# A change to a kernel

A Trainium2 kernel in raw Bass. Each change is traced through the code before it is run; then its result is given, and at the end why.

## The inputs

From the reference program:

~~~python
D_MODEL = 1024
BATCH = 1
SEQ = 1024
DEPTH = 1
DEC_BATCH = 1
DEC_SEQ = 32
PAST_LEN = 256
CHUNK = 64
N_META = 16
HEAD_DIM = 64
A_HEADS = 8
A_KV_HEADS = 2
A_GROUP = A_HEADS // A_KV_HEADS
A_WINDOW = 128
A_WIN_CHUNKS = A_WINDOW // CHUNK
B_HEADS = 8
SB_BLOCK = 128
ROPE_THETA = 10000.0
N_GROUPS = 4
EXPERTS_PER_GROUP = 8
N_EXPERTS = N_GROUPS * EXPERTS_PER_GROUP
TOP_K = 2
D_EXPERT = 512
MOE_BLOCK = 128
LN_EPS = 1e-5
NEG_INF = -1e30
ALPHA = (2 * DEPTH) ** 0.25
BETA_INIT = (8 * DEPTH) ** -0.25
A_Q = A_HEADS * HEAD_DIM
A_KV = A_KV_HEADS * HEAD_DIM
B_W = B_HEADS * HEAD_DIM
OFF_QA = 0
OFF_KA = OFF_QA + A_Q
OFF_VA = OFF_KA + A_KV
OFF_QB = OFF_VA + A_KV
OFF_KB = OFF_QB + B_W
OFF_VB = OFF_KB + B_W
OFF_GA = OFF_VB + B_W
OFF_GB = OFF_GA + D_MODEL
IN_W = OFF_GB + D_MODEL
kernel_name = 'hybrid_swa_sink_stickbreak_hmoe_stream'
~~~

The reference program's inputs, by name, type and shape:

~~~text
x_prompt: float32 [1, 1024, 1024]
x_sample: float32 [1, 32, 1024]
cache_a_k: float32 [1, 1, 128, 2, 64]
cache_a_v: float32 [1, 1, 128, 2, 64]
cache_b_k: float32 [1, 1, 256, 8, 64]
cache_b_v: float32 [1, 1, 256, 8, 64]
meta_tokens: float32 [16, 1024]
w_in: float32 [1, 1024, 4352]
attn_sinks: float32 [1, 8]
w_oa: float32 [1, 512, 1024]
w_ob: float32 [1, 512, 1024]
w_out: float32 [1, 1024, 1024]
ln1_g: float32 [1, 1024]
ln1_b: float32 [1, 1024]
w_router_group: float32 [1, 1024, 4]
b_router_group: float32 [1, 4]
w_router_expert: float32 [1, 1024, 32]
b_router_expert: float32 [1, 32]
w_gate: float32 [1, 32, 1024, 512]
w_up: float32 [1, 32, 1024, 512]
w_down: float32 [1, 32, 512, 1024]
ln2_g: float32 [1, 1024]
ln2_b: float32 [1, 1024]
~~~

## The kernel

This version passes the check below. Parts that the changes do not touch are left out, as marked.

~~~python
from contextlib import ExitStack
import concourse.bass as bass
from concourse import mybir
ALU = mybir.AluOpType
ACT = mybir.ActivationFunctionType
AX = mybir.AxisListType
F32 = mybir.dt.float32
F32R = mybir.dt.float32r
I32 = mybir.dt.int32
U32 = mybir.dt.uint32
P = 128
D = 1024
SEQ, DEC, META, PAST = 1024, 32, 16, 256
TOK = SEQ + DEC + META
LIVE = SEQ + DEC
SAM, MET = SEQ, SEQ + DEC
KD = D // P
HD = 64
NH = 8
PAIRS = NH // 2
NT = SEQ // P
AWIN = 128
NE, NG, EPG = 32, 4, 8
DE = 512
MAXBLK = NE + 2 * LIVE // P
# ... lines 26 to 30 left out
C_QA, C_KA, C_VA, C_QB, C_KB, C_VB = 0, 4, 5, 6, 10, 14
NCH = 18
NROPE = C_VA
TCUT = (0, 358, 716, 1072)
TW = LIVE // 3
BAND = META + 2 * P
AKEYS = DEC + AWIN + META
NUA = NT * PAIRS
# ... lines 39 to 45 left out
Z_A, TURN_A, OUT_A, FILL = 3, 1, 0, 5
# ... lines 47 to 52 left out
UNITS = [(p, i, lo, hi) for p in range(PAIRS) for i in range(NT) for lo, hi in PIECES[i]]
NUNIT = len(UNITS)
UPP = NUNIT // PAIRS
BW = META + 3 * P
SKEYS = META + PAST + DEC
def width(n):
    return SKEYS if n == NUNIT else P * (UNITS[n][3] - UNITS[n][2]) + (META if UNITS[n][2] == 0 else 0)
def opens(n):
# ... lines 61 to 74 stand in the diff
GC = KD * DE
SILU_SET = "silu_and_others"
# ... lines 77 to 87 left out
def rows_of(t):
    return P if t < NT else DEC
def build(nc, io):
    with ExitStack() as ctx:
        def sem(name):
            return ctx.enter_context(nc.semaphore(name))
# ... lines 94 to 99 stand in the diff
                self.at = base
            def take(self, name, shape, dt=F32):
                n = 4
                for k in shape[1:]:
                    n *= k
                t = nc.alloc_sbuf_tensor_at(name, shape, dt, offset=self.at)
                self.at += (n + 31) // 32 * 32
                assert self.at <= limit, (name, self.at, limit)
                return t
            def split(self, name, shape):
                hi = self.take(name + "_hi", shape, F32R)
                raw = nc.alloc_sbuf_tensor_at(name + "_raw", shape, F32, offset=self.at)
                return raw, hi, self.take(name + "_lo", shape, F32R)
        ps = ctx.enter_context(nc.psum_tensor("ps", [P, 8, 512], F32))
        keep = Region((nc.sbuf_base + 31) // 32 * 32)
        const = keep.take("const", [P, K_N])
        ident, ntri, nones, sup, ones, blkmask, rot = (const[:, k:k + P] for k in range(0, 7 * P, P))
# ... lines 117 to 124 left out
        xraw, xh, xl = r.split("xT", [P, KD, TOK])
        U = r.take("U", [P, NCH, TOK])
# ... lines 127 to 149 left out
        a_keys = Region(work - (NCH - C_KA) * TOK * 4)
        kh = a_keys.take("kh", [P, META + SEQ], F32R)
        kl = a_keys.take("kl", [P, META + SEQ], F32R)
        assert a_keys.at <= work - (NCH - C_QB) * TOK * 4
# ... lines 154 to 168 stand in the diff
        cv_b = nc.alloc_sbuf_tensor_at("cv_b", [P, 2, PAIRS * P], F32, offset=u_at(C_KB))
        ck_b = nc.alloc_sbuf_tensor_at("ck_b", [P, PAIRS, PAST], F32, offset=u_at(C_VB))
        oa_lo = nc.alloc_sbuf_tensor_at("oa_lo", [P, 4, TOK], F32R, offset=u_at(C_QA))
        ob_lo = nc.alloc_sbuf_tensor_at("ob_lo", [P, 4, TOK], F32R, offset=u_at(C_QB))
# ... lines 173 to 188 stand in the diff
        moe_small = r.at
        ms_hi = [r.take(f"ms_hi{n}", [P, KD, P], F32R) for n in range(2)]
        ms_lo = [r.take(f"ms_lo{n}", [P, KD, P], F32R) for n in range(2)]
        xn = [r.take(f"xn{n}", [P, D]) for n in range(2)]
        hT = r.take("hT", [P, KD, P])
        g1 = r.take("g1", [P, D])
# ... lines 195 to 200 left out
        b1 = r.take("b1", [P, D])
        g2 = r.take("g2", [P, D])
        b2 = r.take("b2", [P, D])
        wr = r.take("wr", [P, KD, NR])
        rbias = r.take("rbias", [P, NR])
# ... lines 206 to 256 left out
        on = [r.take(f"on{n}", [P, D]) for n in range(2)]
        sems = {}
        def s(name):
            if name not in sems:
# ... lines 261 to 267 stand in the diff
        def halves(t):
            return t.rearrange("p (a c) -> p a c", a=2)
        def as_f32(t):
            return t.bitcast(F32)
        @block.sync
        def _(sp):
# ... lines 274 to 286 left out
            for k in range(2, NCH):
                sp.wait_ge(s("u_mm"), 3 * (k - 1))
                sp.dma_start(wraw[k % 2][:], io["w_u"][CHUNKS[k]]).then_inc(s(f"w_in{k % 2}"), 16)
                if k == FIRST + 1:
                    sp.wait_ge(s("u_out"), 3)
                    sp.dma_start(io["vat"], U[:, C_VA, SEQ - AWIN:MET]).then_inc(s("a_stored"), 16)
                    sp.wait_ge(s("rope_done"), 3)
# ... lines 294 to 328 stand in the diff
                M = rows_of(t)
                sp.wait_ge(s("h_done"), t + 1)
                sp.dma_start(h_rows[P * t:P * t + M, :], hkeep[0:M, t, :]).then_inc(s("rows_out"), 16)
                if t + 2 < NTL:
                    M2 = rows_of(t + 2)
                    sp.dma_start(xn[t % 2][0:M2, :], io["x_nat"][P * (t + 2):P * (t + 2) + M2, :]
                                 ).then_inc(s(f"xn_in{t % 2}"), 16)
            def load_piece(e, n, q):
                c = slice(2 * PIECE * q, 2 * PIECE * q + 2 * PIECE)
                src = io["w_moe"][bass.ds(e, 1), n, :, c].rearrange("a p c -> (a p) c")
# ... lines 339 to 348 left out
            with sp.Fori(1, NE) as e:
# ... lines 350 to 362 stand in the diff
        @block.tensor
        def _(pe):
# ... lines 365 to 465 left out
            def a_values(n):
# ... lines 467 to 470 left out
                for t in range(nb + 1):
                    for g in range(2):
                        rows, x = slice(HD * g, HD * g + HD), pts[:, P * (2 * t + g):P * (2 * t + g) + P]
# ... lines 474 to 480 left out
            def as_values():
# ... lines 482 to 484 left out
                for k, v in enumerate((cv_a, van_m, van_s)):
                    for g in range(2):
                        rows = slice(HD * g, HD * g + HD)
# ... lines 488 to 510 left out
            def b_block(k):
                return ps[:, 4 + k // 4, P * (k % 4):P * (k % 4) + P]
            def b_scores(n):
# ... lines 514 to 520 stand in the diff
                    pe.wait_ge(s("b_vstaged"), 1)
                for q, k in ((qh, kh), (ql, kh), (qh, kl)):
                    for a in range(2):
                        rows = slice(HD * a, HD * a + HD)
# ... lines 525 to 532 left out
            def b_turn_values(p):
                pe.wait_ge(s("b_turned"), TURN_OF_V[p])
                for t in range(NT):
                    last = pe.transpose(b_block(t), U[:, C_VB + p, P * t:P * t + P], ident)
                last.then_inc(s("b_turn"), 1)
            def b_turn(n):
                p, i, lo, hi = UNITS[n]
                off = 0 if lo else META
                pe.wait_ge(s("b_w"), n + 1)
# ... lines 542 to 551 stand in the diff
                tile = NT * p + i
                pe.wait_ge(s("b_turned"), TURN_OF_W[n] + 1)
                if n % UPP == 0:
# ... lines 555 to 575 stand in the diff
                    rows = slice(HD * a, HD * a + HD)
                    for m in range(PAIRS):
                        o = ps[DEC * m:DEC * m + DEC, 2 * (n % 2) + a, :]
                        q = qs[rows, m, :]
# ... lines 580 to 588 left out
            def s_turn():
                n = NUNIT
# ... lines 591 to 597 stand in the diff
                    last = pe.transpose(b_block(4 * a + 3)[0:DEC, :], w[:, META + PAST:SKEYS], ident)
                last.then_inc(s("b_turn"), 1)
            def s_values():
                n = NUNIT
                pe.wait_ge(s("b_turned"), TURN_OF_W[n] + 1)
                pe.wait_ge(s("b_out"), NT * PAIRS)
                for a in range(2):
# ... lines 605 to 617 stand in the diff
            for n in range(NUNIT):
                if n + 2 < NUNIT and (n + 2) % UPP:
                    b_scores(n + 2)
# ... lines 621 to 666 stand in the diff
                if t:
                    pe.wait_ge(s("hT_out"), 2 * t)
                for k in range(KD):
                    last = pe.transpose(ps[:, 4 + k // 4, P * (k % 4):P * (k % 4) + M],
                                        hkeep[0:M, t, P * k:P * k + P], ident[0:M, 0:M])
                last.then_inc(s("hT_tr"), 1)
# ... lines 673 to 678 stand in the diff
                    last = pe.matmul(ps[0:M, 6, 0:NR], hT[:, k, 0:M], wr[:, k, :], start=k == 0, stop=k == KD - 1)
                last.then_inc(s("r_mm"), 1)
            def route_places(t):
                M = rows_of(t)
                pe.wait_ge(s("r_chosen"), t + 1)
                if t:
# ... lines 685 to 691 stand in the diff
                pe.wait_ge(s("ms_split"), t + 1)
                if t >= 2:
                    pe.wait_ge(s("r_added"), t - 1)
                for k in range(KD):
                    if t == 0:
                        pe.wait_ge(s("o_split"), k + 1)
                    elif k == 7:
                        turn_rows(t - 1)
                    for c in range(2):
                        o, cols = ps[0:M, 2 * n + c, :], slice(512 * c, 512 * c + 512)
# ... lines 702 to 771 left out
        def _(act):
# ... lines 773 to 836 left out
            def stage_kq(p):
                act.activation(kh[:, 0:META], U[:, C_KB + p, MET:TOK], ACT.Copy).then_inc(s("b_hikq"), 1)
                act.activation(kh[:, META:META + SEQ], U[:, C_KB + p, 0:SEQ], ACT.Copy).then_inc(s("b_hikq"), 1)
                act.activation(qh[:], U[:, C_QB + p, 0:SEQ], ACT.Copy, scale=SCALE).then_inc(s("b_hikq"), 1)
            def weigh(n):
                W, z = width(n), ps[:, 2 * (n % 2):2 * (n % 2) + 2, 0:width(n)]
                act.wait_ge(s("b_z"), n + 1)
# ... lines 844 to 867 stand in the diff
                           ).then_inc(s("b_vsmall_out"), 1)
            act.activation(vall_s[:].rearrange("p a c -> p (a c)"), ps[0:DEC, 7, :], ACT.Copy
# ... lines 870 to 923 stand in the diff
                    act.wait_ge(s("o_mm"), t - 1)
                act.activation(ms_hi[n][:, :, 0:M], mT[:, :, P * t:P * t + M], ACT.Copy).then_inc(s("ms_hi"), 1)
# ... lines 926 to 938 left out
            def route_exp(t):
# ... lines 940 to 942 left out
                               accum_out=col(M, 5, 0, 1)).then_inc(s("r_exp"), 1)
# ... lines 944 to 954 stand in the diff
                if t:
# ... lines 956 to 958 left out
                    route_exp(t - 1)
# ... lines 960 to 966 stand in the diff
                act.wait_ge(s("y_read"), 2 * done)
                act.dma_start(y_rows[bass.ds(P * (done - 1), P), :], yb[:]).then_inc(s("rows_out"), 16)
            def round_third(n, e, pieces=range(4)):
                for q in pieces:
                    if q % 2 == 0:
                        act.wait_ge(s(E_IN[n][q // 2]), E_IN_BEFORE[n][q // 2] + 16 * e + 16)
# ... lines 973 to 979 stand in the diff
                act.wait_ge(s("xb_tr"), b + 1)
                for c in range(2):
                    act.activation(xb_hi[:, 4 * c:4 * c + 4, :], ps[:, 2 + c, :].rearrange("p (k m) -> p k m", k=4),
                                   ACT.Copy).then_inc(s("xb_hi"), 1)
            def round_h(half, b):
                act.wait_ge(s("hb_tr"), 2 * b + (half + 1))
# ... lines 986 to 1036 left out
        def _(dve):
# ... lines 1038 to 1126 left out
                    dve.tensor_copy(U[:, C_QA + m, P * i:P * i + P], ps[:, OUT_A, 0:P]).then_inc(s("a_out"), 1)
# ... lines 1128 to 1149 left out
            def sticks(n):
                W, x = width(n), left[n % 2]
                dve.wait_ge(s("b_keep"), n + 1)
                if n >= 2:
                    dve.wait_ge(s("b_w"), n - 1)
                if not opens(n):
                    dve.wait_ge(s("b_scan"), 2 * n)
# ... lines 1157 to 1222 stand in the diff
            link(dve.memset(onehot[:], 0.0))
            def ms_rest(t):
                M, n = rows_of(t), t % 2
                dve.wait_ge(s("ms_hi"), t + 1)
                dve.tensor_tensor(ms_lo[n][:, :, 0:M], mT[:, :, P * t:P * t + M], as_f32(ms_hi[n][:, :, 0:M]),
                                  ALU.subtract).then_inc(s("ms_split"), 1)
# ... lines 1229 to 1282 left out
            def place(t):
# ... lines 1284 to 1286 left out
                link(dve.tensor_tensor(posx[0:M], onehot[0:M, t],
                                       ps[0:M, 7, 0:NE].rearrange("p (o e) -> p o e", o=1).to_broadcast([M, 2, NE]),
                                       ALU.mult))
                link(dve.tensor_reduce(loc[0:M, t, :], posx[0:M], AX.X, ALU.add))
                dve.scalar_tensor_tensor(out=vdest[0:M, t, :], in0=exk[0:M, t, :], scalar=float(VROWS),
                                         in1=loc[0:M, t, :], op0=ALU.mult, op1=ALU.add).then_inc(s("r_dest"), 1)
# ... lines 1293 to 1302 stand in the diff
                if t == 0:
                    dve.wait_ge(s("ln_in"), 16 * 6)
# ... lines 1305 to 1432 left out
        def _(pool):
            pool.wait_ge(s("rope_done"), 3 * NROPE)
            pool.tensor_copy(qas_s[:], U[:, C_QA:C_QA + 4, SAM:MET]).then_inc(s("as_staged"), 1)
            for i in range(NT):
                pool.wait_ge(s("a_qhi"), i + 1)
                pool.tensor_tensor(qal[i % 2][:], U[:, C_QA:C_QA + 4, P * i:P * i + P], as_f32(qah[i % 2][:]),
                                   ALU.subtract).then_inc(s("a_qlo"), 1)
            pool.wait_ge(s("a_out"), NUA + 1)
# ... lines 1441 to 1451 stand in the diff
                pool.tensor_tensor(v[:, 4:5], v[:, 2:3], const[0:M, K_HALF:K_HALF + 1], ALU.pow
                                   ).then_inc(s("rstd"), 1)
                pool.wait_ge(s("rstd"), 2 * n + 1)
                pool.tensor_tensor(v[:, 5:6], v[:, 3:4], v[:, 4:5], ALU.mult).then_inc(s("rstd"), 1)
# ... lines 1456 to 1542 left out
    cols = [np.eye(P), -1.0 * (i[:, None] >= i), -np.ones((P, P)), i[:, None] < i, np.ones((P, P)),
            np.where(i[:, None] >= i, NEG, 0.0), rot, band, smask.reshape(P, -1),
            np.broadcast_to(np.arange(MAXBLK + 1), (P, MAXBLK + 1)), P * np.arange(NTL)[None] + i[:, None],
            np.full((P, 1), -0.5)]
# ... lines 1547 to 1560 left out
    gates = NH * HD + 2 * P + 3 * NH * HD
# ... lines 1562 to 1572 left out
    d["w_mix"] = np.stack([tiles(ga), tiles(gb), np.concatenate([tiles(woa), tiles(a["w_ob"][0])], axis=2)], axis=1)
# ... lines 1574 to 1593 left out
    io = {k: nc.dram_tensor(k, v.shape, mybir.dt.from_np(v.dtype), kind="ExternalInput").ap()
          for k, v in arrays.items()}
    for k, shape in _OUTS.items():
        io[k] = nc.dram_tensor(k, shape, F32, kind="ExternalOutput").ap()
# ... lines 1598 to 1606 left out
~~~

## The check

Each version is built for the chip and then run in the instruction-level simulator with its race detector on. The run must end, and the outputs must be finite and agree with the reference within bounds. A version can fail by a data race, a semaphore race, a deadlock, NaN or inf, wrong values, a read of memory that it has not written, or a refusal by the build. The simulator fills memory that was never written with NaN and refuses most reads of bytes that still belong to an earlier tile.

## Change 1, to the kernel above

~~~diff
--- before.py
+++ after.py
@@ -61,14 +61,26 @@
     return n == NUNIT or UNITS[n][3] == UNITS[n][1] + 1
 def closes(n):
     return n == NUNIT or UNITS[n][2] == 0
+def refills(n):
+    return not opens(n) or (n >= 2 and not opens(n - 2))
 TURNS = [("v", 0)]
 for _n in range(NUNIT):
     TURNS.append(("w", _n))
-    if _n % UPP == UPP // 2 and _n < NUNIT - UPP:
-        TURNS.append(("v", _n // UPP + 1))
+    if _n and _n % UPP == 0:
+        TURNS.append(("v", _n // UPP))
 TURNS.append(("w", NUNIT))
 TURN_OF_W = {n: k for k, (what, n) in enumerate(TURNS) if what == "w"}
 TURN_OF_V = {p: k for k, (what, p) in enumerate(TURNS) if what == "v"}
+NGATE = 2 * KD
+NTHIRD = 3 * NGATE
+LATE = 3
+OUT_B, GATE_B = 6, 7
+def gates_by(n):
+    return max(0, n - 1) * (NTHIRD - LATE) // (NUNIT - 2)
+GATE_OF = {n: gates_by(n) - 1 for n in range(NUNIT) if gates_by(n) > gates_by(n - 1)}
+assert sorted(GATE_OF.values()) == list(range(NTHIRD - LATE))
+def gate_bank(f):
+    return GATE_B if f < NTHIRD - 2 else 4 + f - (NTHIRD - 2)
 NTL = NT + 1
 NR = NG + NE
 VROWS = NTL * P
@@ -94,6 +106,7 @@
         limit = nc.sbuf_usable_end
         tok_table = nc.dram_tensor("tok_table", [NE * VROWS, 1], I32, kind="Internal").ap()
         h_rows = nc.dram_tensor("h_rows", [LIVE, D], F32, kind="Internal").ap()
+        gates = nc.dram_tensor("gates", [KD, P, 2, LIVE], F32, kind="Internal").ap()
         y_rows = nc.dram_tensor("y_rows", [MAXBLK * P, D], F32, kind="Internal").ap()
         class Region:
             def __init__(self, base):
@@ -154,15 +167,17 @@
         r = Region(work)
         qh = r.take("qh", [P, SEQ], F32R)
         ql = r.take("ql", [P, SEQ], F32R)
-        vn = [r.take(f"vn{n}", [P, NT, P]) for n in range(2)]
+        vn = r.take("vn", [P, NT, P])
         vall_m = r.take("vall_m", [META, PAIRS, P])
         vall_s = r.take("vall_s", [DEC, PAIRS, P])
         keep_b = [r.take(f"keep{n}", [P, 2, BW]) for n in range(2)]
-        wgt = [r.take(f"wgt{n}", [P, 2, BW]) for n in range(3)]
+        wgt = [r.take(f"wgt{n}", [P, 2, BW]) for n in range(2)]
         left = [r.take(f"left{n}", [P, 2, BW + 1]) for n in range(2)]
-        wt = [r.take(f"wt{n}", [P, 8 * P]) for n in range(2)]
+        wt = r.take("wt", [P, 8 * P])
         ident_r, mask_r = (r.take(f"{n}_r", [P, P], F32R) for n in ("ident", "mask"))
         qs = r.take("qs", [P, PAIRS, DEC])
+        graw, ghi, glo = zip(*[r.split(f"wgate{n}", [P, KD, P]) for n in range(2)])
+        sgt = [r.take(f"sgt{n}", [P, TW]) for n in range(2)]
         def u_at(c):
             return nc_u + c * TOK * 4
         nc_u = work - NCH * TOK * 4
@@ -173,16 +188,17 @@
         oa_hi = nc.alloc_sbuf_tensor_at("oa_hi", [P, 4, TOK], F32R, offset=u_at(C_KB))
         ob_hi = nc.alloc_sbuf_tensor_at("ob_hi", [P, 4, TOK], F32R, offset=u_at(C_VB))
         r = Region(u_at(C_KA))
-        sig = [[r.take(f"sig{n}{w}", [P, TW]) for w in "ab"] for n in range(2)]
-        mixa = r.take("mixa", [P, TW])
-        mixb = r.take("mixb", [P, TW])
+        back = [r.take("back0", [P, 2, LIVE])]
         assert r.at <= u_at(C_QB)
         r = Region(work)
         mT = r.take("mT", [P, KD, LIVE])
         after_m = r.at
-        graw, ghi, glo = zip(*[r.split(f"wmix{n}", [P, KD, P]) for n in range(3)])
+        mraw, mhi, mlo = zip(*[r.split(f"wmix{n}", [P, KD, P]) for n in range(2)])
+        back.append(r.take("back1", [P, 2, LIVE]))
         r = Region(base)
         oraw, ohi, olo = r.split("wout", [P, KD, D])
+        mixa = r.take("mixa", [P, TW])
+        mixb = r.take("mixb", [P, TW])
         assert r.at <= nc_u
         r = Region(nc_u)
         hkeep = r.take("hkeep", [P, NTL, D])
@@ -261,7 +277,7 @@
                 sems[name] = sem(name)
             return sems[name]
         E_IN = [("g_in0", "w_in0"), ("g_in1", "w_in1"), ("g_in2", "g_in3")]
-        E_IN_BEFORE = [(16 * KD, 16 * (NCH // 2)), (16 * KD, 16 * (NCH // 2)), (16 * KD, 0)]
+        E_IN_BEFORE = [(0, 16 * (NCH // 2)), (0, 16 * (NCH // 2)), (0, 0)]
         block = ctx.enter_context(nc.Block())
         def col(M, n, a, b):
             return rt[0:M, 8 * n + a:8 * n + b]
@@ -294,35 +310,58 @@
                     sp.dma_start(io["kat"], U[:, C_KA, SEQ - AWIN:MET]).then_inc(s("a_stored"), 16)
                     sp.dma_start(ck_a[:], io["ck_a"]).then_inc(s("cache_in"), 16)
                     sp.dma_start(cv_a[:], io["cv_a"]).then_inc(s("cache_in"), 16)
+            sp.wait_ge(s("a_out"), NUA + 1)
+            for c in range(2):
+                sp.dma_start(graw[c][:], io["w_mix"][0, c]).then_inc(s(f"gate_in{c}"), 16)
             sp.wait_ge(s("u_out"), 3 * NCH)
-            sp.dma_start(io["kvb"], U[:, C_KB:NCH, 0:MET]).then_inc(s("stored"), 16)
-            sp.dma_start(y_rows[NE * P:MAXBLK * P, :].rearrange("(b p) d -> p b d", p=P),
-                         U[:, C_KB:C_KB + 1, 0:D].to_broadcast([P, MAXBLK - NE, D])).then_inc(s("stored"), 16)
-            sp.wait_ge(s("stored"), 16 * 2)
+            sp.dma_start(io["kvb"], U[:, C_KB:NCH, 0:MET]).then_inc(s("b_stored"), 16)
+            sp.wait_ge(s("b_stored"), 16)
             sp.wait_ge(s("cache_in"), 16 * 2)
             sp.wait_ge(s("b_lokq"), 3)
             sp.dma_start(cv_b[:], io["cv_b"]).then_inc(s("cache_in"), 16)
             sp.wait_ge(s("b_turn"), TURN_OF_V[0] + 1)
             sp.dma_start(ck_b[:], io["ck_b"]).then_inc(s("cache_in"), 16)
+            def put_gate(f):
+                c, j = f // 3, f % 3
+                sp.wait_ge(s("gate_sig"), f + 1)
+                sp.dma_start(gates[c // 2, :, c % 2, TW * j:TW * j + TW], sgt[f % 2][:]).then_inc(s(f"gate_put{f % 2}"), 16)
+            def take_mix(i):
+                sp.dma_start(mraw[i % 2][:], io["w_mix"][i, 2]).then_inc(s(f"mix_in{i % 2}"), 16)
+            def take_gates(i):
+                for n in range(2):
+                    sp.wait_ge(s(f"gate_put{n}"), 16 * 3 * (i + 1))
+                sp.dma_start(back[i % 2][:], gates[i]).then_inc(s(f"back_in{i % 2}"), 16)
+            for f in range(NTHIRD - LATE):
+                put_gate(f)
+                c, j = f // 3, f % 3
+                if j == 2 and c + 2 < NGATE:
+                    sp.dma_start(graw[c % 2][:], io["w_mix"][(c + 2) // 2, c % 2]).then_inc(s(f"gate_in{c % 2}"), 16)
+                if 0 <= f // 3 < (MAXBLK - NE) // 2 and f % 3 == 1:
+                    g = NE + 2 * (f // 3)
+                    sp.dma_start(y_rows[P * g:P * g + 2 * P, :].rearrange("(b p) d -> p b d", p=P),
+                                 as_f32(xh[:, 0:1, 0:D]).to_broadcast([P, 2, D])).then_inc(s("stored"), 16)
             sp.wait_ge(s("s_out"), 2)
-            for n in range(3):
-                sp.dma_start(graw[n][:], io["w_mix"][0, n]).then_inc(s(f"g_in{n}"), 16)
-            with sp.Fori(1, KD) as i:
-                for n in range(3):
-                    sp.wait_ge(s(f"w_used{n}"), i)
-                    sp.dma_start(graw[n][:], io["w_mix"][bass.ds(i, 1), n].rearrange("a p k c -> (a p) k c")
-                                 ).then_inc(s(f"g_in{n}"), 16)
-            for n in range(3):
-                sp.wait_ge(s(f"w_used{n}"), KD)
-            sp.wait_ge(s("m_out"), 3 * KD + 1)
+            sp.wait_ge(s("b_out"), NT * PAIRS)
+            take_mix(0)
+            take_gates(0)
+            for f in range(NTHIRD - LATE, NTHIRD):
+                put_gate(f)
+            take_mix(1)
+            take_gates(1)
             for k in range(KD):
                 sp.dma_start(oraw[:, k, :], io["w_out"][k]).then_inc(s(f"k_in{k}"), 16)
-                if k == 0:
-                    for n in range(2):
-                        sp.dma_start(xn[n][:], io["x_nat"][P * n:P * n + P, :]).then_inc(s(f"xn_in{n}"), 16)
-                    for dst, src in ((g1, "ln1_g"), (b1, "ln1_b"), (g2, "ln2_g"), (b2, "ln2_b"), (rbias, "b_r")):
-                        sp.dma_start(dst[:], io[src].partition_broadcast(P)).then_inc(s("ln_in"), 16)
-                    sp.dma_start(wr[:], io["w_r"]).then_inc(s("ln_in"), 16)
+                if k + 2 < KD:
+                    sp.wait_ge(s("x_mm"), 3 * k + 3)
+                    take_mix(k + 2)
+                    sp.wait_ge(s("m_out"), 3 * k + 4)
+                    take_gates(k + 2)
+            sp.wait_ge(s("x_mm"), 3 * KD)
+            sp.wait_ge(s("m_out"), 3 * KD + 1)
+            for n in range(2):
+                sp.dma_start(xn[n][:], io["x_nat"][P * n:P * n + P, :]).then_inc(s(f"xn_in{n}"), 16)
+            for dst, src in ((rbias, "b_r"), (g1, "ln1_g"), (b1, "ln1_b"), (g2, "ln2_g"), (b2, "ln2_b")):
+                sp.dma_start(dst[:], io[src].partition_broadcast(P)).then_inc(s("ln_in"), 16)
+            sp.dma_start(wr[:], io["w_r"]).then_inc(s("ln_in"), 16)
             sp.wait_ge(s("zeros"), 1)
             sp.dma_start(tok_table.rearrange("(p c) o -> p (c o)", p=P), zeros_i[:]).then_inc(s("stored"), 16)
             for t in range(NTL):
@@ -350,13 +389,14 @@
                 b = sp.value_load(last_blk[0:1, bass.ds(e - 1, 1)], min_val=0, max_val=MAXBLK - 2) + 1
                 for n in range(3):
                     for q in range(2):
-                        sp.wait_ge(s(f"w_used{n}"), KD - 1 + q + 2 * b)
+                        sp.wait_ge(s(f"w_used{n}"), 2 * b - 1 + q)
                         load_piece(e, n, q)
             for t in range(NTL):
                 M = rows_of(t)
                 sp.wait_ge(s("out_done"), t + 1)
                 sp.dma_start(io["y"][P * t:P * t + M, :], on[t % 2][0:M, :]).then_inc(s(f"y_out{t % 2}"), 16)
-            sp.wait_ge(s("stored"), 16 * 3)
+            sp.wait_ge(s("stored"), 16 * 9)
+            sp.wait_ge(s("b_stored"), 16)
             sp.wait_ge(s("a_stored"), 16 * 2)
             sp.wait_ge(s("y_out0"), 16 * ((NTL + 1) // 2))
             sp.wait_ge(s("y_out1"), 16 * (NTL // 2))
@@ -514,7 +554,7 @@
                 p, i, lo, hi = UNITS[n]
                 W, k0 = width(n), META + P * lo if lo else 0
                 if n >= 2:
-                    pe.wait_ge(s("b_sig"), n - 1)
+                    pe.wait_ge(s("b_keep"), n - 1)
                 if n % UPP == 0:
                     pe.wait_ge(s("b_lokq"), 3 * p + 3)
                 if n == 0:
@@ -542,10 +582,10 @@
                 pe.wait_ge(s("b_turned"), TURN_OF_W[n])
                 for t in range(hi - lo):
                     for a in range(2):
-                        last = pe.transpose(b_block(2 * t + a), wgt[n % 3][:, a, off + P * t:off + P * t + P], ident)
+                        last = pe.transpose(b_block(2 * t + a), wgt[n % 2][:, a, off + P * t:off + P * t + P], ident)
                 if lo == 0:
                     for a in range(2):
-                        last = pe.transpose(b_block(2 * hi + a)[0:META, :], wgt[n % 3][:, a, 0:META], ident)
+                        last = pe.transpose(b_block(2 * hi + a)[0:META, :], wgt[n % 2][:, a, 0:META], ident)
                 last.then_inc(s("b_turn"), 1)
             def b_values(n):
                 p, i, lo, hi = UNITS[n]
@@ -555,21 +595,21 @@
                     pe.wait_ge(s("b_turned"), TURN_OF_V[p] + 1)
                 if n == 0:
                     pe.wait_ge(s("b_vsmall_out"), 2)
-                if opens(n) and tile >= 2:
-                    pe.wait_ge(s("b_out"), tile - 1)
+                if opens(n) and tile:
+                    pe.wait_ge(s("b_out"), tile)
                 for t in range(hi - lo + (lo == 0)):
                     for a in range(2):
                         rows = slice(HD * a, HD * a + HD)
-                        x = wt[n % 2][:, P * (2 * t + a):P * (2 * t + a) + P]
+                        x = wt[:, P * (2 * t + a):P * (2 * t + a) + P]
                         meta = t == hi - lo
-                        last = pe.matmul(ps[rows, 6 + tile % 2, 0:P],
-                                         vall_m[:, p, rows] if meta else vn[p % 2][:, lo + t, rows],
+                        last = pe.matmul(ps[rows, OUT_B, 0:P],
+                                         vall_m[:, p, rows] if meta else vn[:, lo + t, rows],
                                          x[0:META, :] if meta else x, start=opens(n) and t == 0, stop=meta,
                                          skip_group_check=True)
                 last.then_inc(s("b_pv"), 1)
             def s_scores():
                 n = NUNIT
-                pe.wait_ge(s("b_sig"), n - 1)
+                pe.wait_ge(s("b_keep"), n - 1)
                 pe.wait_ge(s("cache_in"), 16 * 4)
                 pe.wait_ge(s("s_q"), 1)
                 for a in range(2):
@@ -591,7 +631,7 @@
                 pe.wait_ge(s("b_w"), n + 1)
                 pe.wait_ge(s("b_turned"), TURN_OF_W[n])
                 for a in range(2):
-                    w = wgt[n % 3][:, a, :]
+                    w = wgt[n % 2][:, a, :]
                     pe.transpose(b_block(4 * a), w[:, META:META + P], ident)
                     pe.transpose(b_block(4 * a + 1), w[:, META + P:META + PAST], ident)
                     pe.transpose(b_block(4 * a + 2)[0:META, :], w[:, 0:META], ident)
@@ -605,13 +645,28 @@
                     rows = slice(HD * a, HD * a + HD)
                     for m in range(PAIRS):
                         h = 2 * m + a
-                        o = ps[rows, 6 + a, DEC * m:DEC * m + DEC]
+                        o = ps[rows, OUT_B, DEC * m:DEC * m + DEC]
                         for k, v in enumerate((cv_b[:, 0, HD * h:HD * h + HD], cv_b[:, 1, HD * h:HD * h + HD],
                                                vall_m[:, m, rows], vall_s[:, m, rows])):
                             at = P * (4 * a + k) + DEC * m
-                            x = wt[n % 2][0:(P, P, META, DEC)[k], at:at + DEC]
+                            x = wt[0:(P, P, META, DEC)[k], at:at + DEC]
                             last = pe.matmul(o, v, x, start=k == 0, stop=k == 3, skip_group_check=True)
                 last.then_inc(s("b_pv"), 1)
+            def gate_third(f):
+                c, j = divmod(f, 3)
+                cols = slice(TW * j, TW * j + TW)
+                o = ps[:, gate_bank(f), 0:TW]
+                if j == 0:
+                    pe.wait_ge(s("gate_split"), c + 1)
+                if f == 0:
+                    pe.wait_ge(s("b_vsmall_out"), 2)
+                elif gate_bank(f) == GATE_B:
+                    pe.wait_ge(s("gate_sig"), f)
+                for k in range(KD):
+                    pe.matmul(o, ghi[c % 2][:, k, :], xh[:, k, cols], start=k == 0, stop=False)
+                    pe.matmul(o, ghi[c % 2][:, k, :], xl[:, k, cols], start=False, stop=False)
+                    last = pe.matmul(o, glo[c % 2][:, k, :], xh[:, k, cols], start=False, stop=k == KD - 1)
+                last.then_inc(s("gate_mm"), 1)
             b_turn_values(0)
             b_scores(0)
             b_scores(1)
@@ -621,46 +676,36 @@
                 if n + 2 == NUNIT:
                     s_scores()
                 b_turn(n)
-                if n % UPP == UPP // 2 and n < NUNIT - UPP:
-                    b_turn_values(n // UPP + 1)
                 if n:
                     b_values(n - 1)
+                if n in GATE_OF:
+                    gate_third(GATE_OF[n])
+                if n and n % UPP == 0:
+                    b_turn_values(n // UPP)
                 if n + 2 < NUNIT and (n + 2) % UPP == 0:
                     b_scores(n + 2)
             s_turn()
             b_values(NUNIT - 1)
             s_values()
-            def mix_thirds(i, odd):
+            for f in range(NTHIRD - LATE, NTHIRD):
+                gate_third(f)
+            def mix_third(i, j):
+                q, cols = 3 * i + j, slice(TW * j, TW * j + TW)
+                pe.wait_ge(s("mix_split"), i + 1)
+                if q >= 2:
+                    pe.wait_ge(s("m_read"), q + 1)
+                for w, (hi, lo) in enumerate(((oa_hi, oa_lo), (ob_hi, ob_lo))):
+                    if q == 0:
+                        pe.wait_ge(s("oa_split"), w + 1)
+                    o = ps[:, 2 * (q % 2) + w, 0:TW]
+                    for k in range(4):
+                        pe.matmul(o, mhi[i % 2][:, 4 * w + k, :], hi[:, k, cols], start=k == 0, stop=False)
+                        pe.matmul(o, mhi[i % 2][:, 4 * w + k, :], lo[:, k, cols], start=False, stop=False)
+                        last = pe.matmul(o, mlo[i % 2][:, 4 * w + k, :], hi[:, k, cols], start=False, stop=k == 3)
+                last.then_inc(s("x_mm"), 1)
+            for i in range(KD):
                 for j in range(3):
-                    bank = 4 * ((odd + j) % 2)
-                    cols = slice(TW * j, TW * j + TW)
-                    for n in range(3):
-                        if j == 0:
-                            pe.wait_ge(s("g_split"), 3 * i + (n + 1))
-                        if j == 0 and n == 2:
-                            pe.wait_ge(s("oa_split"), 2)
-                        if n == 0:
-                            pe.wait_ge(s("m_read"), 3 * i + (j + 1))
-                        for k in range(KD):
-                            if n < 2:
-                                o, hi, lo, first, end = ps[:, bank + n, 0:TW], xh[:, k, cols], xl[:, k, cols], \
-                                    k == 0, k == KD - 1
-                            else:
-                                src = (oa_hi, oa_lo) if k < 4 else (ob_hi, ob_lo)
-                                o, hi, lo = ps[:, bank + 2 + k // 4, 0:TW], src[0][:, k % 4, cols], \
-                                    src[1][:, k % 4, cols]
-                                first, end = k % 4 == 0, k % 4 == 3
-                            pe.matmul(o, ghi[n][:, k, :], hi, start=first, stop=False)
-                            pe.matmul(o, ghi[n][:, k, :], lo, start=False, stop=False)
-                            last = pe.matmul(o, glo[n][:, k, :], hi, start=False, stop=end)
-                        if j == 2:
-                            last.then_inc(s(f"w_used{n}"), 1)
-                        elif n == 2:
-                            last.then_inc(s("m_mm"), 1)
-            pe.wait_ge(s("s_out"), 2)
-            with pe.Fori(0, KD // 2) as i:
-                mix_thirds(2 * i, 0)
-                mix_thirds(2 * i + 1, 1)
+                    mix_third(i, j)
             def turn_rows(t):
                 M = rows_of(t)
                 pe.wait_ge(s("h_done"), t + 1)
@@ -673,6 +718,8 @@
             def route_logits(t):
                 M = rows_of(t)
                 pe.wait_ge(s("hT_out"), 2 * t + 2)
+                if t == 0:
+                    pe.wait_ge(s("ln_in"), 16 * 6)
                 if t:
                     pe.wait_ge(s("r_read"), t)
                 for k in range(KD):
@@ -685,7 +732,6 @@
                     pe.wait_ge(s("r_seen"), t)
                 pe.matmul(ps[0:M, 7, 0:NE], sup[0:M, 0:M], chosen[0:M, :], start=True, stop=False)
                 pe.matmul(ps[0:M, 7, 0:NE], ones[:, 0:M], seen[:], start=False, stop=True).then_inc(s("r_pos"), 1)
-            pe.wait_ge(s("ln_in"), 16 * 6)
             pe.wait_ge(s("m_read"), 3 * KD + 2)
             for t in range(NTL):
                 M, n = rows_of(t), t % 2
@@ -844,24 +890,29 @@
                 if n >= 2:
                     act.wait_ge(s("b_scan"), 2 * n - 2)
                 act.activation(keep_b[n % 2][:, :, 0:W], z, ACT.Sigmoid, scale=-1.0).then_inc(s("b_keep"), 1)
-                if n >= 3:
-                    act.wait_ge(s("b_turn"), TURN_OF_W[n - 3] + 1)
-                act.activation(wgt[n % 3][:, :, 0:W], z, ACT.Sigmoid).then_inc(s("b_sig"), 1)
             def turned(k):
                 return ps[:, 4:6, :].rearrange("p b c -> p (b c)")[:, 0:P * k]
             def drain_turn(n):
                 p, i, lo, hi = UNITS[n]
                 k = 2 * (hi - lo) + (2 if lo == 0 else 0)
                 act.wait_ge(s("b_turn"), TURN_OF_W[n] + 1)
-                if n >= 2:
-                    act.wait_ge(s("b_pv"), n - 1)
-                act.activation(wt[n % 2][:, 0:P * k], turned(k), ACT.Copy).then_inc(s("b_turned"), 1)
+                if n:
+                    act.wait_ge(s("b_pv"), n)
+                act.activation(wt[:, 0:P * k], turned(k), ACT.Copy).then_inc(s("b_turned"), 1)
             def drain_values(p):
                 act.wait_ge(s("b_turn"), TURN_OF_V[p] + 1)
-                if p >= 2:
-                    act.wait_ge(s("b_pv"), UPP * (p - 1))
-                act.activation(vn[p % 2][:].rearrange("p t c -> p (t c)"), turned(NT), ACT.Copy
+                if p:
+                    act.wait_ge(s("b_pv"), UPP * p)
+                act.activation(vn[:].rearrange("p t c -> p (t c)"), turned(NT), ACT.Copy
                                ).then_inc(s("b_turned"), 1)
+            def gate_sigmoid(f):
+                act.wait_ge(s("gate_mm"), f + 1)
+                if f >= 2:
+                    act.wait_ge(s(f"gate_put{f % 2}"), 16 * (f // 2))
+                act.activation(sgt[f % 2][:], ps[:, gate_bank(f), 0:TW], ACT.Sigmoid).then_inc(s("gate_sig"), 1)
+            def gate_round(c):
+                act.wait_ge(s(f"gate_in{c % 2}"), 16 * (c // 2) + 16)
+                act.activation(ghi[c % 2][:], graw[c % 2][:], ACT.Copy).then_inc(s("gate_hi"), 1)
             stage_kq(0)
             act.wait_ge(s("b_vsmall"), 1)
             act.activation(vall_m[:].rearrange("p a c -> p (a c)"), ps[0:META, 6, :], ACT.Copy
@@ -870,54 +921,47 @@
                            ).then_inc(s("b_vsmall_out"), 1)
             drain_values(0)
             weigh(0)
+            for c in range(2):
+                gate_round(c)
             for n in range(NUNIT):
                 weigh(n + 1)
                 if (n + 1) % UPP == UPP - 1 and n + 1 < NUNIT - 1:
                     act.wait_ge(s("b_z"), n + 2)
                     stage_kq((n + 1) // UPP + 1)
                 drain_turn(n)
-                if n % UPP == UPP // 2 and n < NUNIT - UPP:
-                    drain_values(n // UPP + 1)
+                if n in GATE_OF:
+                    c, j = divmod(GATE_OF[n], 3)
+                    gate_sigmoid(GATE_OF[n])
+                    if j == 0 and c and c + 1 < NGATE:
+                        gate_round(c + 1)
+                if n and n % UPP == 0:
+                    drain_values(n // UPP)
             act.wait_ge(s("b_turn"), TURN_OF_W[NUNIT] + 1)
-            act.wait_ge(s("b_pv"), NUNIT - 1)
-            act.activation(wt[NUNIT % 2][:], turned(8), ACT.Copy).then_inc(s("b_turned"), 1)
+            act.wait_ge(s("b_pv"), NUNIT)
+            act.activation(wt[:], turned(8), ACT.Copy).then_inc(s("b_turned"), 1)
+            act.wait_ge(s("b_out"), NT * PAIRS)
+            act.wait_ge(s("b_stored"), 16)
             act.wait_ge(s("b_pv"), NUNIT + 1)
             for a in range(2):
                 rows = slice(HD * a, HD * a + HD)
                 act.activation(U[rows, C_QB:C_QB + PAIRS, SAM:MET],
-                               ps[rows, 6 + a, 0:PAIRS * DEC].rearrange("p (m q) -> p m q", m=PAIRS), ACT.Copy
+                               ps[rows, OUT_B, 0:PAIRS * DEC].rearrange("p (m q) -> p m q", m=PAIRS), ACT.Copy
                                ).then_inc(s("s_out"), 1)
             act.wait_ge(s("s_out"), 2)
-            act.wait_ge(s("b_out"), NT * PAIRS)
-            act.wait_ge(s("stored"), 16 * 2)
+            def mix_round(i):
+                act.wait_ge(s(f"mix_in{i % 2}"), 16 * (i // 2) + 16)
+                act.activation(mhi[i % 2][:], mraw[i % 2][:], ACT.Copy).then_inc(s("mix_hi"), 1)
             act.activation(oa_hi[:, :, 0:LIVE], U[:, C_QA:C_QA + 4, 0:LIVE], ACT.Copy).then_inc(s("oa_hi"), 1)
-            def round_mix(i, n):
-                act.wait_ge(s(f"g_in{n}"), 16 * i + 16)
-                act.activation(ghi[n][:], graw[n][:], ACT.Copy).then_inc(s("g_hi"), 1)
-            def gate_thirds(i, odd, last):
-                for j in range(3):
-                    if j < 2:
-                        act.wait_ge(s("m_mm"), 2 * i + (j + 1))
-                    else:
-                        if not last:
-                            round_mix(i + 1, 0)
-                        act.wait_ge(s("w_used2"), i + 1)
-                    act.wait_ge(s("m_read"), 3 * i + (j + 1))
-                    for w in range(2):
-                        act.activation(sig[(odd + j) % 2][w][:], ps[:, 4 * ((odd + j) % 2) + w, 0:TW], ACT.Sigmoid
-                                       ).then_inc(s("sig"), 1)
-                if not last:
-                    round_mix(i + 1, 1)
-                    round_mix(i + 1, 2)
-            round_mix(0, 0)
-            round_mix(0, 1)
+            mix_round(0)
             act.activation(ob_hi[:, :, 0:LIVE], U[:, C_QB:C_QB + 4, 0:LIVE], ACT.Copy).then_inc(s("oa_hi"), 1)
-            round_mix(0, 2)
-            with act.Fori(0, KD // 2 - 1) as i:
-                gate_thirds(2 * i, 0, False)
-                gate_thirds(2 * i + 1, 1, False)
-            gate_thirds(KD - 2, 0, False)
-            gate_thirds(KD - 1, 1, True)
+            for f in range(NTHIRD - LATE, NTHIRD):
+                gate_sigmoid(f)
+            act.preload_act_table_set("exp_and_others")
+            for i in range(KD):
+                if i + 1 < KD:
+                    mix_round(i + 1)
+                act.wait_ge(s(f"k_in{i}"), 32)
+                act.activation(ohi[:, i, :], oraw[:, i, :], ACT.Copy).then_inc(s("o_hi"), 1)
             def ms_round(t):
                 M, n = rows_of(t), t % 2
                 if t >= 2:
@@ -944,11 +988,7 @@
                 act.wait_ge(s("r_gap"), t + 1)
                 act.activation(col(M, 7, 0, 1), col(M, 6, 0, 1), ACT.Exp).then_inc(s("r_exp"), 1)
             act.wait_ge(s("m_out"), 3 * KD + 1)
-            act.preload_act_table_set("exp_and_others")
             ms_round(0)
-            for k in range(KD):
-                act.wait_ge(s(f"k_in{k}"), 32)
-                act.activation(ohi[:, k, :], oraw[:, k, :], ACT.Copy).then_inc(s("o_hi"), 1)
             for t in range(NTL):
                 if t + 1 < NTL:
                     ms_round(t + 1)
@@ -960,7 +1000,7 @@
             hT_drain(NTL - 1)
             route_exp(NTL - 1)
             def drain_y(done):
-                act.wait_ge(s("w_used2"), KD + 2 * done)
+                act.wait_ge(s("w_used2"), 2 * done)
                 act.wait_ge(s("rows_out"), 16 * (NTL - 1) + 16 * done)
                 for c in range(2):
                     act.activation(yb[:, 512 * c:512 * c + 512], ps[:, 5 + c, :], ACT.Copy).then_inc(s("y_read"), 1)
@@ -973,7 +1013,7 @@
                     c = slice(PIECE * q, PIECE * q + PIECE)
                     act.activation(e_hi[n][:, c], e_raw[n][:, c], ACT.Copy).then_inc(s("e_hi"), 1)
             def silu(half, b):
-                act.wait_ge(s(f"w_used{half}"), KD + 2 + 2 * b)
+                act.wait_ge(s(f"w_used{half}"), 2 * b + 2)
                 act.activation(sg[:, HH * half:HH * half + HH], ps[:, half, 0:HH], ACT.Silu
                                ).then_inc(s("silu"), 1)
             def round_x(b):
@@ -1157,66 +1197,79 @@
                     first = BW - width(n - 1)
                     dve.tensor_copy(x[:, :, BW:BW + 1], left[(n - 1) % 2][:, :, first:first + 1]
                                     ).then_inc(s("b_carry"), 1)
+                elif refills(n):
+                    dve.memset(x[:, :, BW:BW + 1], 1.0).then_inc(s("b_carry"), 1)
                 for a in range(2):
                     k = keep_b[n % 2][:, a, 0:W][:, ::-1]
                     start = 1.0 if opens(n) else left[(n - 1) % 2][:, a, first:first + 1]
                     dve.tensor_tensor_scan(x[:, a, BW - W:BW][:, ::-1], k, k, start, ALU.mult, ALU.bypass
                                            ).then_inc(s("b_scan"), 1)
                 dve.wait_ge(s("b_scan"), 2 * n + 2)
-                dve.wait_ge(s("b_carry"), sum(not opens(k) for k in range(n + 1)) + 1)
-                dve.wait_ge(s("b_sig"), n + 1)
-                w = wgt[n % 3][:, :, 0:W]
-                dve.tensor_tensor(w, w, x[:, :, BW + 1 - W:BW + 1], ALU.mult).then_inc(s("b_w"), 1)
+                dve.wait_ge(s("b_carry"), sum(refills(k) for k in range(n + 1)) + 1)
+                if n >= 2:
+                    dve.wait_ge(s("b_turn"), TURN_OF_W[n - 2] + 1)
+                dve.tensor_tensor(wgt[n % 2][:, :, 0:W], x[:, :, BW + 1 - W:BW + 1], x[:, :, BW - W:BW],
+                                  ALU.subtract).then_inc(s("b_w"), 1)
             def drain_of(n):
                 p, i, lo, hi = UNITS[n]
                 tile = NT * p + i
                 dve.wait_ge(s("b_pv"), n + 1)
-                dve.tensor_copy(U[:, C_QB + p, P * i:P * i + P], ps[:, 6 + tile % 2, 0:P]).then_inc(s("b_out"), 1)
+                dve.tensor_copy(U[:, C_QB + p, P * i:P * i + P], ps[:, OUT_B, 0:P]).then_inc(s("b_out"), 1)
             dve.tensor_scalar(qs[:], U[:, C_QB:C_QB + PAIRS, SAM:MET], SCALE, None, ALU.mult
                               ).then_inc(s("s_q"), 1)
             dve.memset(left[0][:, :, BW:BW + 1], 1.0)
             dve.memset(left[1][:, :, BW:BW + 1], 1.0).then_inc(s("b_carry"), 1)
+            def gate_rest(c):
+                dve.wait_ge(s("gate_hi"), c + 1)
+                dve.tensor_tensor(glo[c % 2][:], graw[c % 2][:], as_f32(ghi[c % 2][:]), ALU.subtract
+                                  ).then_inc(s("gate_split"), 1)
             stage_rest(0)
             for n in range(NUNIT + 1):
                 sticks(n)
+                if n == 0:
+                    gate_rest(0)
+                    gate_rest(1)
                 if n % UPP == UPP - 2 and n < NUNIT - UPP:
                     stage_rest(n // UPP + 1)
                 if n >= 2 and closes(n - 2):
                     drain_of(n - 2)
+                if n in GATE_OF and GATE_OF[n] % 3 == 1 and 3 < GATE_OF[n] < NTHIRD - 3:
+                    gate_rest(GATE_OF[n] // 3 + 1)
             drain_of(NUNIT - 1)
-            def rest_mix(i, n):
-                dve.wait_ge(s("g_hi"), 3 * i + (n + 1))
-                dve.tensor_tensor(glo[n][:], graw[n][:], as_f32(ghi[n][:]), ALU.subtract).then_inc(s("g_split"), 1)
-            def mix_of(i, odd, last):
-                for j in range(3):
-                    bank = (odd + j) % 2
-                    if j == 2 and not last:
-                        rest_mix(i + 1, 0)
-                    dve.wait_ge(s("m_out"), 3 * i + (j + 1))
-                    dve.wait_ge(s("sig"), 6 * i + (2 * j + 2))
-                    dve.tensor_tensor(mixa[:], sig[bank][0][:], ps[:, 4 * bank + 2, 0:TW], ALU.mult
-                                      ).then_inc(s("m_a"), 1)
-                    dve.tensor_tensor(mixb[:], sig[bank][1][:], ps[:, 4 * bank + 3, 0:TW], ALU.mult
-                                      ).then_inc(s("m_read"), 1)
-                    dve.wait_ge(s("m_a"), 3 * i + (j + 1))
-                    dve.wait_ge(s("m_read"), 3 * i + (j + 3))
-                    dve.tensor_tensor(mT[:, bass.ds(i, 1), TW * j:TW * j + TW], mixa[:], mixb[:], ALU.add
-                                      ).then_inc(s("m_out"), 1)
-                if not last:
-                    rest_mix(i + 1, 1)
-                    rest_mix(i + 1, 2)
-            rest_mix(0, 0)
-            rest_mix(0, 1)
+            def mix_rest(i):
+                dve.wait_ge(s("mix_hi"), i + 1)
+                dve.tensor_tensor(mlo[i % 2][:], mraw[i % 2][:], as_f32(mhi[i % 2][:]), ALU.subtract
+                                  ).then_inc(s("mix_split"), 1)
             for n, (hi, lo, c) in enumerate(((oa_hi, oa_lo, C_QA), (ob_hi, ob_lo, C_QB))):
                 dve.wait_ge(s("oa_hi"), n + 1)
                 dve.tensor_tensor(lo[:, :, 0:LIVE], U[:, c:c + 4, 0:LIVE], as_f32(hi[:, :, 0:LIVE]), ALU.subtract
                                   ).then_inc(s("oa_split"), 1)
-            rest_mix(0, 2)
-            with dve.Fori(0, KD // 2 - 1) as i:
-                mix_of(2 * i, 0, False)
-                mix_of(2 * i + 1, 1, False)
-            mix_of(KD - 2, 0, False)
-            mix_of(KD - 1, 1, True)
+                if n == 0:
+                    mix_rest(0)
+            def mix_of(i, j):
+                q, cols = 3 * i + j, slice(TW * j, TW * j + TW)
+                if j == 0:
+                    dve.wait_ge(s(f"back_in{i % 2}"), 16 * (i // 2) + 16)
+                if q == 0:
+                    dve.wait_ge(s("gate_mm"), NTHIRD)
+                dve.wait_ge(s("x_mm"), q + 1)
+                dve.wait_ge(s("m_out"), q + 1)
+                dve.tensor_tensor(mixa[:], back[i % 2][:, 0, cols], ps[:, 2 * (q % 2), 0:TW], ALU.mult
+                                  ).then_inc(s("m_a"), 1)
+                dve.tensor_tensor(mixb[:], back[i % 2][:, 1, cols], ps[:, 2 * (q % 2) + 1, 0:TW], ALU.mult
+                                  ).then_inc(s("m_read"), 1)
+                dve.wait_ge(s("m_a"), q + 1)
+                dve.wait_ge(s("m_read"), q + 3)
+                dve.tensor_tensor(mT[:, i, cols], mixa[:], mixb[:], ALU.add).then_inc(s("m_out"), 1)
+            for i in range(KD):
+                for j in range(3):
+                    mix_of(i, j)
+                    if j == 0 and i + 1 < KD:
+                        mix_rest(i + 1)
+                    if j == 1:
+                        dve.wait_ge(s("o_hi"), i + 1)
+                        dve.tensor_tensor(olo[:, i, :], oraw[:, i, :], as_f32(ohi[:, i, :]), ALU.subtract
+                                          ).then_inc(s("o_split"), 1)
             dve.wait_ge(s("m_out"), 3 * KD + 1)
             link(dve.memset(rt[:], -3e38))
             link(dve.memset(seen[:], 0.0))
@@ -1293,10 +1346,6 @@
                 dve.tensor_tensor(seen[0:M, :], seen[0:M, :], chosen[0:M, :], ALU.add).then_inc(s("r_seen"), 1)
                 dve.wait_ge(s("r_seen"), t + 1)
             ms_rest(0)
-            for k in range(KD):
-                dve.wait_ge(s("o_hi"), k + 1)
-                dve.tensor_tensor(olo[:, k, :], oraw[:, k, :], as_f32(ohi[:, k, :]), ALU.subtract
-                                  ).then_inc(s("o_split"), 1)
             for t in range(NTL):
                 if t + 1 < NTL:
                     ms_rest(t + 1)
@@ -1441,11 +1490,12 @@
             for dst, src in ((ident_r, ident), (mask_r, blkmask)):
                 last = pool.tensor_copy(dst[:], src)
             last.then_inc(s("b_vstaged"), 1)
-            pool.wait_ge(s("w_used2"), KD)
+            pool.wait_ge(s("x_mm"), 3 * KD)
+            pool.wait_ge(s("m_out"), 3 * KD + 1)
             pool.memset(zeros_i[:], 0).then_inc(s("zeros"), 1)
             pool.tensor_copy(tokid[:], const[:, K_TOK:K_TOK + NTL]).then_inc(s("pool_step"), 1)
             pool.wait_ge(s("pool_step"), 1)
-            pool.wait_ge(s("stored"), 16 * 3)
+            pool.wait_ge(s("stored"), 16 * 9)
             def rstd(n, M):
                 v = mv[n % 2][0:M]
                 pool.wait_ge(s("var_out"), 2 * n + 2)
~~~

### Trace

1. Hunks in order. Header: `refills`, the `TURNS` order, the gate schedule, `OUT_B, GATE_B = 6, 7`. DRAM `gates`. SBUF: single `vn` and `wt`, two `wgt`, new `graw/ghi/glo`, `sgt`, `back`, `mraw/mhi/mlo`; `mixa`/`mixb` moved behind `wout`. `E_IN_BEFORE` loses its KD terms. SP: new put, take and load sequence; y_rows fill now read from `xh`. PE: scores wait `b_keep`, single buffers, `gate_third`, `mix_third`. ACT: second sigmoid dropped, gate and mix rounding added. DVE: weights by subtraction, `gate_rest`, `mix_of`. Pool: new waits and `stored` at 16*9.

2. Gate schedule. `PIECES` is left out; `wt` of 8 blocks and BW = META + 3P suggest pieces of at most three blocks, so UPP = 15 and NUNIT = 60. Then gates_by(n) = 45(n-1)//58: the first third falls at n = 3 (90//58 = 1), and n = 59 gives 45. The slope is below 1, so the assert holds. Thirds 0..44 run inside the loop and 45..47 after it.

3. Is the subtraction the right weight? `x` at BW-W+j+1 holds the product before key j, and BW-W+j the product after it. The difference is (1-keep) times the product before, as wanted. An opening unit needs `x[BW]` = 1. If n-2 wrote a carry there, `refills(n)` is true and the memset restores 1.0; otherwise the slot still holds 1. The waited count, `sum(refills(k) ...) + 1`, matches the increments plus the initial one.

4. Single `wt`, `vn` and bank 6. `drain_turn(n)` waits `b_pv` >= n, so values(n-1) have finished with `wt`. `drain_values(p)` waits UPP*p, and PE issues values(n-1) before `b_turn_values(n // UPP)`. At n = 15 the TURNS order is w15, v1, w16, the same as on PE and ACT. Bank 6 is reopened after `b_out` >= tile; DVE drains unit n-2 in its trip n, needing only values(n-2) from PE trip n-1. No cycle appears.

5. `wgt` with two slots: DVE waits `TURN_OF_W[n - 2] + 1` before writing. For n = 60 that is unit 58, turned in PE trip 58. Scores reuse a z bank after `b_keep` >= n-1, and weigh is now the only reader.

6. Gate weight buffers. raw and lo share an address by `split`. c = 2 is loaded after put_gate(2), which waits `gate_sig` >= 3, so matmuls of c = 0 have ended. ACT rounds c = 2 at f = 3, DVE forms the rest at f = 4, PE needs it at f = 6. At the end, f = 42 rounds c = 15, f = 43 splits it, and f = 45 uses it. Banks: f = 45 in 7 after `gate_sig` >= 45; f = 46 and 47 in 4 and 5, whose last transposes were drained before `s_values` passed its `b_turned` wait.

7. Could the shared `gate_put` semaphores be met by the wrong DMA? ACT waits 16*(f//2) before refilling `sgt[f%2]`, so each parity has only one put in flight. `take_gates(i)` needs thirds 6i..6i+5, three of each parity, and waits 16*3*(i+1). The DRAM read is ordered for its own thirds.

8. SBUF overlays, in bytes from `work`. B phase: qh, ql, vn end at 12288; vall_m, vall_s at 16384; keep at 22784; wgt at 29184; left (3232 each) at 35648; wt at 39744; ident_r, mask_r at 40768; qs at 41280; gate buffers (8192 each) at 57664. So `sgt[0]` is 57664..59072 and `sgt[1]` is 59072..60480. Mix phase: mT ends at 33792, the two wmix at 50176, and `back[1]` (2*1056*4 = 8448) is 50176..58624.

9. So `back[1]` covers the first 960 bytes of `sgt[0]`. Who last reads `sgt[0]`? put_gate(46), an SP DMA. The loop ends with puts 46 and 47, then `take_mix(1)` and `take_gates(1)`, whose DMA writes `back[1]`. Its waits are `gate_put0` and `gate_put1` >= 16*3*2 = 96. Put 46 is the 24th even put and completes only at 384. Put 44 has landed, since sigmoid 46 waited for it, but nothing printed waits for put 46 before this write.

10. Does the shared SP queue close it? The Trainium skill's DMA page says placing a dependent DMA on the same queue is no substitute for waiting on the earlier completion semaphore. It does say that a later descriptor's completion implies an earlier one's read is finished, but that is about completion and leaves the later write unfenced. The code itself waits `b_stored` before loading `cv_b` over bytes an SP DMA reads. The first overlapping access pair is therefore unordered by any wait.

11. Other uses of that overlay. `mraw[0]` (37888..41984) touches wt, ident_r, mask_r, qs and the head of ghi0; s_out and put_gate(44) close these. `mraw[1]` (46080..50176) touches ghi1, closed by `gate_sig` >= 48. `back[0]` lies over kh/kl, read last by scores, closed by `s_out`.

12. The y_rows fill. Eight DMAs read `xh[:, 0:1, 0:D]` to fill blocks 32..47 of y_rows in pairs, counting `stored` to 8; the table makes 9, matching all waits. But `ohi[:, 0, :]` occupies the same bytes at `base`, if xT starts there (that line is left out). ACT writes it after `k_in0` >= 32. The old ACT wait on `stored` became `b_stored`, so no wait on these reads is printed before that write: a second hazard of the same kind, though far apart in time.

13. Mix chain. q = 0 needs `oa_split` and `mix_split`; q >= 2 waits `m_read` >= q+1, which with the initial 2 means third q-2 was read. take_mix(k+2) follows `x_mm` >= 3k+3 and take_gates(k+2) follows `m_out` >= 3k+4, so both slots are free. mixa at base+65536 overlays the tail of xl, closed by `gate_mm` >= NTHIRD. ACT needs k_in i, issued in SP trip i after trip i-1's waits; no cycle.

14. `w_used` loses its KD base: 2b-1+q, 2*done and 2*b+2 all drop exactly KD. The expert increments are left out, so their count rests on the old constants.

15. Weighing: arithmetic, counts and liveness hold. The fault met first in run order is put_gate(46) reading `sgt[0]` against `take_gates(1)` writing `back[1]`, with the `xh` fill reads against `ohi` behind it. Both pairs lack a completion wait on every schedule; only a checker that grants order to one DMA queue would spare them. A data race is the forecast.

Verdict before the run: it fails with a data race (chance of passing: 33 in 100).

### Result

The version passed the check. It also gave the right result on a Trainium2 chip.

## Why change 1 passed

A near version failed with a data race:

~~~text
RaceCondition: Single-core race (core 0)
WRITE(zeros_i_165) without proper synchronization with prior op READ(back1_125) which is DVE instruction #762, but this WRITE is only synchronized with DVE instructions through #760.
Prior Instruction I-10181 : DVE TensorTensor wait:S[m_out]>=23 out=[dt.float32@mixa_129_set:[[352, 128], [1, 352]]] in=[dt.float32@back1_125_set+352:[[2112, 128], [1, 352]], dt.float32@ps_set:[[4096, 128], [1, 352]]] op=AluOpType.mult  update:S[m_a]++1
Current Instruction I-11326 :  PL Memset wait:S[x_mm]>=24 out=[dt.int32@zeros_i_165_set:[[288, 128], [1, 288]]] mode=Const constant=0  update:S[zeros]++1
~~~

From that version to this one:

~~~diff
--- before.py
+++ after.py
@@ -1492,4 +1492,5 @@
             last.then_inc(s("b_vstaged"), 1)
             pool.wait_ge(s("x_mm"), 3 * KD)
+            pool.wait_ge(s("m_out"), 3 * KD + 1)
             pool.memset(zeros_i[:], 0).then_inc(s("zeros"), 1)
             pool.tensor_copy(tokid[:], const[:, K_TOK:K_TOK + NTL]).then_inc(s("pool_step"), 1)
~~~

The riskiest place is Pool's `zeros_i` memset. The change replaces `pool.wait_ge(s("w_used2"), KD)` and puts `back[1]`, a DVE operand, in reused bytes; the near version's message shows that `zeros_i` overlaps them.

With `x_mm` >= 24 alone, PE has issued and finished third 23. That third waits `m_read` >= 24, which, with two initial counts, covers DVE's reads through third 21 only. The message names the next one: the TensorTensor with `wait:S[m_out]>=23` reads `back1` at +352, which is third 22 (i = 7, j = 1). It is DVE #762, while the memset was ordered only through #760.

The added `pool.wait_ge(s("m_out"), 3 * KD + 1)` is 25: one initial count plus 24 adds. Each add waits for its own `m_a` and `m_read`, so every read of `back` has ended. SP carries the same pair of waits before its `xn` and `ln_in` loads. The rule, completion of the reader before the overwrite, comes from the message and these code waits.

`put_gate(46)` against `take_gates(1)` was not reported. Likely the checker orders a read and a later write on SP's one queue; no run isolates it.

The trace in hindsight. Steps 9 and 10 went wrong as a forecast. The 960-byte overlap and the missing wait are real and stand in the passing version, but "The first overlapping access pair is therefore unordered by any wait" was taken as a reported race. Both DMAs run on SP's queue and put 128 partitions outermost, so by the DMA page's account each partition's read starts first on the same engine. That page guarantees the earlier read only at the later completion, so the chip pass is not proof.

The second hazard claimed in step 12 is false by the rule quoted in step 10, and step 15 repeats it in "Both pairs lack a completion wait on every schedule". ACT writes `ohi[:, 0, :]` after `k_in0`, raised by a later 128-partition DMA on that queue; its completion implies that the `xh` fill's reads have finished.

Step 13 closed the mix chain without visiting the Pool memset, though step 1 listed "Pool: new waits". Counting `m_read` against `x_mm` would have shown why `m_out` is needed.

Step 11 also missed that `mraw[1]` covers part of `graw[0]`/`glo[0]`; `gate_sig` >= 48 closes that too.

To carry over. When a new buffer is laid over reused bytes, count each later writer's wait against the buffer's last reader, not just against the producer feeding that reader. For a DMA read followed on the same queue by a DMA write, separate a missing wait from what queue order gives before calling it a race.
